# A change to a kernel

A Trainium2 kernel in Tile. Each change is traced through the code before it is run; then its result is given, and at the end why.

## The inputs

From the reference program:

~~~python
D_MODEL = 1024
BATCH = 1
SEQ = 1024
DEPTH = 1
CTX_LEN = 256
GRID_W = 64
EPS = 1e-6
N_MOD = 6
A_WIDTH = D_MODEL
A_GROUPS = 8
A_GROUP_DIM = A_WIDTH // A_GROUPS
A_CHUNK = 128
B_HEADS = 4
B_DK = D_MODEL // 2 // B_HEADS
B_DV = D_MODEL // B_HEADS
B_QK_WIDTH = B_HEADS * B_DK
B_V_WIDTH = B_HEADS * B_DV
GATE_RANK = 16
GATE_TEMP = 16.0
GLA_CHUNK = 64
D_FF = ((8 * D_MODEL // 3 + 255) // 256) * 256
IN_SIZES = (A_WIDTH, A_WIDTH, B_QK_WIDTH, B_QK_WIDTH, B_V_WIDTH, B_V_WIDTH,
            GATE_RANK, GATE_RANK, D_MODEL, D_MODEL)
kernel_name = "hybrid_gmlp_gla_diffusion_block"
_first_inputs = setup_inputs
_narrow_inputs = setup_inputs
~~~

The reference program's inputs, by name, type and shape:

~~~text
x: float32 [1, 1024, 1024]
c: float32 [1, 1024]
ctx: float32 [1, 256, 1024]
c_ctx: float32 [1024]
w_ada: float32 [1, 1024, 6144]
b_ada: float32 [1, 6144]
norm1_g: float32 [1, 1024]
w_in: float32 [1, 1024, 7200]
ln_v_g: float32 [1, 1024]
ln_v_b: float32 [1, 1024]
w_spatial: float32 [1, 8, 128, 128]
b_spatial: float32 [1, 8, 128]
w_alpha_f: float32 [1, 16, 512]
b_alpha_f: float32 [1, 512]
w_alpha_b: float32 [1, 16, 512]
b_alpha_b: float32 [1, 512]
gla_norm_g: float32 [1, 1024]
w_branch_a: float32 [1, 1024, 1024]
w_branch_b: float32 [1, 1024, 1024]
w_out: float32 [1, 1024, 1024]
norm2_g: float32 [1, 1024]
w_ffn_in: float32 [1, 1024, 5632]
w_ffn_out: float32 [1, 2816, 1024]
final_norm_g: float32 [1024]
~~~

## The kernel

This version passes the check below. Parts that the changes do not touch are left out, as marked.

~~~python
from contextlib import ExitStack
import concourse.bass as bass
import concourse.tile as tile
from concourse import mybir
from concourse.masks import make_identity
from concourse._compat import with_exitstack
F32 = mybir.dt.float32
F32R = mybir.dt.float32r
U32 = mybir.dt.uint32
AF = mybir.ActivationFunctionType
ALU = mybir.AluOpType
AX = mybir.AxisListType
PSUM = bass.MemoryType.PSUM
P = 128
T = 1024
TC = 256
D = 1024
KT = D // P
NT = T // P
NTC = TC // P
HEADS = 4
DV = 256
EPS = 1e-6
C_U, C_V, C_Q, C_K, C_VV, C_R, C_AF, C_GA, C_GB = 0, 1024, 2048, 2560, 3072, 4096, 5120, 5152, 6176
DFF = 2816
NF = DFF // P
@with_exitstack
def block_kernel(
    ctx: ExitStack,
    tc: tile.TileContext,
    x,
    c,
    ctx_in,
    c_ctx,
    w_ada,
    b_ada,
    norm1_g,
# ... lines 38 to 52 left out
    w_ffn_out,
    final_norm_g,
    out,
):
# ... lines 57 to 61 left out
    cst = ctx.enter_context(tc.tile_pool(name="cst", bufs=1))
    slots = ctx.enter_context(tc.tile_pool(name="slots", bufs=40))
    wraw = ctx.enter_context(tc.tile_pool(name="wraw", bufs=3))
    wspl = ctx.enter_context(tc.tile_pool(name="wspl", bufs=4))
    scope = ctx.enter_context(ExitStack())
    small = scope.enter_context(tc.tile_pool(name="small", bufs=2))
    dram = ctx.enter_context(tc.tile_pool(name="dram", bufs=1, space=bass.MemoryType.DRAM))
    psm = ctx.enter_context(tc.tile_pool(name="psm", bufs=4, space=PSUM))
    psg = ctx.enter_context(tc.tile_pool(name="psg", bufs=4, space=PSUM))
    uid = [0]
    def nm(s):
        uid[0] += 1
        return f"{s}_{uid[0]}"
    def slot(shape, dt=F32):
        return slots.tile(shape, dt, tag="s", name=nm("s"))
    def bank(shape=(P, 512)):
        return psm.tile(list(shape), F32, tag="m", name=nm("m"))
    def gbank(shape=(P, 512)):
        return psg.tile(list(shape), F32, tag="g", name=nm("g"))
    def f(ap):
        return ap.bitcast(F32)
    ident = cst.tile([P, P], F32, name="ident")
    make_identity(nc, ident)
    prow_c = cst.tile([16, P], F32, name="prow_c")
    nc.sync.dma_start(prow_c[0:8, :], c[0].rearrange("(k p) -> k p", p=P))
    nc.sync.dma_start(prow_c[8:16, :], c_ctx.rearrange("(k p) -> k p", p=P))
    prow = cst.tile([48, P], F32, name="prow")
# ... lines 89 to 94 left out
    for n2 in range(2):
        nc.gpsimd.dma_start(brow[n2], b_ada[0:1, n2 * 1024:(n2 + 1) * 1024])
    sel = cst.tile([1, 4], F32, name="sel")
    nc.vector.memset(sel[:, 0:2], 1.0)
    nc.vector.memset(sel[:, 2:4], 0.0)
    ones = cst.tile([P, P], F32, name="ones")
    nc.vector.memset(ones, 1.0)
    nhalf = cst.tile([P, 8], F32, name="nhalf")
    nc.vector.memset(nhalf, -0.5)
    mtmp = slot([P, 2, P])
    mask_up = cst.tile([P, P], U32, name="mask_up")
    mask_lo = cst.tile([P, P], U32, name="mask_lo")
    nc.gpsimd.affine_select(out=mtmp[:, 0, :], in_=ones, pattern=[[1, P]], compare_op=ALU.is_ge, fill=0.0, base=0, channel_multiplier=-1)
    nc.gpsimd.affine_select(out=mtmp[:, 1, :], in_=ones, pattern=[[-1, P]], compare_op=ALU.is_ge, fill=0.0, base=0, channel_multiplier=1)
    nc.vector.tensor_copy(mask_up, mtmp[:, 0, :])
    nc.vector.tensor_copy(mask_lo, mtmp[:, 1, :])
    gab = slot([P, KT, 32])
    nc.gpsimd.dma_start(gab, w_in[:, C_AF:C_AF + 32].rearrange("(k p) f -> p k f", p=P))
    wg = slot([P, 512])
    nc.gpsimd.memset(wg, 0.0)
    for d, wa in enumerate((w_alpha_f[0], w_alpha_b[0])):
        for q in range(3):
            nc.gpsimd.dma_start(wg[64 * d + 16 * q:64 * d + 16 * q + 16, :], wa)
    wsc = slot([P, 2, 512], F32R)
    wgt, scanm = wsc[:, 0, :], wsc[:, 1, :]
    sm = slot([P, 512])
    nc.gpsimd.memset(sm, 1.0)
    nc.gpsimd.memset(sm.rearrange("p (c t) -> p c t", t=64)[:, :, 0:1], 0.0)
    nc.gpsimd.tensor_copy(scanm, sm)
    attzt = slot([P, 2, 512])
    nc.gpsimd.memset(attzt, 0.0)
    attz = [attzt[:, i, :] for i in range(2)]
    ptp = gbank()
    nc.tensor.transpose(ptp[:, :16], prow_c, ident[:16, :16])
    cs = cst.tile([P, KT, 2], F32, name="cs")
# ... lines 130 to 133 left out
    cs4 = cst.tile([P, KT, 4], F32R, name="cs4")
    nc.vector.tensor_copy(cs4[:, :, 0:2], cs)
    nc.vector.tensor_sub(cs4[:, :, 2:4], cs, f(cs4[:, :, 0:2]))
    pcol = cst.tile([P, 48], F32, name="pcol")
    n1c, n2c, lngc, lnbc, glac = (pcol[:, 8 * i:8 * i + 8] for i in range(5))
    bac = (pcol[:, 40:44], pcol[:, 44:48])
    def rstd_of(ss, n, width):
        r = small.tile([P, 8], F32, tag="rstd", name=nm("rstd"), bufs=6)
        nc.vector.tensor_scalar(r[:, :n], ss, 1.0 / width, EPS, op0=ALU.mult, op1=ALU.add)
        nc.gpsimd.tensor_tensor(r[:, :n], r[:, :n], nhalf[:, :n], op=ALU.pow)
        return r
    def rms_scaled(xt, dst=None):
        if dst is None:
            dst = slot([P, D])
        ss = small.tile([P, 1], F32, tag="ss", name=nm("ss"), bufs=4)
        nc.scalar.activation(dst, xt, AF.Square, accum_out=ss)
        r = rstd_of(ss, 1, D)
        nc.vector.tensor_scalar(dst, xt, r[:, 0:1], None, op0=ALU.mult)
        return dst
    def modulate_T(xn_tiles, ks, dst, scale, shift, flip):
        n = P * len(xn_tiles)
        pt = gbank()
        for i, k in enumerate(ks):
            for j, xt in enumerate(xn_tiles):
                nc.tensor.transpose(pt[:, i * n + j * P:i * n + (j + 1) * P], xt[:, k * P:(k + 1) * P], ident)
        for i, k in enumerate(ks):
            src, hi_ap, lo_ap = pt[:, i * n:(i + 1) * n], dst(0, k), dst(1, k)
            raw = small.tile([P, 512], F32, tag="raw", name=nm("raw"), bufs=4)
            nc.scalar.activation(hi_ap, src, AF.Identity, bias=shift(k), scale=scale(k))
            nc.vector.tensor_scalar(raw[:, :n], src, scale(k), shift(k), op0=ALU.mult, op1=ALU.add)
            (nc.gpsimd if flip(k) else nc.vector).tensor_sub(lo_ap, raw[:, :n], f(hi_ap))
    class Fm:
        def __init__(self, halves=2):
            self.t = [[[] for _ in range(KT // 2)] for _ in range(2)]
            for _ in range(halves):
                self.more()
        def more(self):
            for part in range(2):
                for k in range(KT // 2):
                    self.t[part][k].append(slot([P, 2, 512], F32R))
        def get(self, part, k, t0, n):
            h, o = divmod(t0, 512)
            return self.t[part][k // 2][h][:, k % 2, o:o + n]
    def normed(xs, fm_get, scale, shift):
        for t0 in range(0, len(xs), 4):
            grp = xs[t0:t0 + 4]
            w = P * len(grp)
            each = 512 // w
            for k in range(0, KT, each):
                modulate_T(grp, range(k, k + each), lambda part, k: fm_get(part, k, t0 * P, w), scale, shift, lambda k: k % 2 == 1)
    hc = [[slot([P, 4, TC], F32R) for _ in range(2)] for _ in range(2)]
    def hc_get(part, k, t0, n):
        return hc[part][k // 4][:, k % 4, t0:t0 + n]
    lo_sub = [None]
    def split_w(raw, shape, pool=None):
        if pool is None:
            hi = wspl.tile(shape, F32R, tag="w", name=nm("whi"))
            lo = wspl.tile(shape, F32R, tag="w", name=nm("wlo"))
        else:
            hi, lo = slot(shape, F32R), slot(shape, F32R)
        nc.scalar.copy(hi, raw)
        lo_sub[0] = nc.vector.tensor_sub(lo, raw, f(hi)).ins
        return hi, lo
    def raw_w(shape):
        return wraw.tile(shape, F32, tag="r", name=nm("wr"))
    first = [None]
    def load_in_order(dst, src):
        if first[0] is None:
            first[0] = nc.sync.dma_start(dst, src).ins
        else:
            with tc.issue_after(first[0]):
                first[0] = nc.sync.dma_start(dst, src).ins
    nload = [0]
    def load_w(dst, src):
        nload[0] += 1
        if nload[0] <= 3:
            load_in_order(dst, src)
        else:
            with tc.issue_after(first[0]):
                nc.sync.dma_start(dst, src)
    def load_fm(w, c0):
        raw = raw_w([P, KT, P])
        load_w(raw, w[:, c0:c0 + P].rearrange("(k p) f -> p k f", p=P))
        return split_w(raw, [P, KT, P])
    PASS = ((0, 0), (0, 1), (1, 0))
    def mm_fm(ps, ws, get, t0, n, nk=KT):
        for k in range(nk):
            for i, (a, b) in enumerate(PASS):
                nc.tensor.matmul(ps, ws[a][:, k, :], get(b, k, t0, n), start=k == 0 and i == 0, stop=k == nk - 1 and i == 2)
    def tm_unit(w, c0, get, nt, evac):
        banks = [bank((P, 2, 256)) for _ in range(nt // 2)]
        for kh in range(2):
            raw = raw_w([P, 4, 256])
            load_w(raw, w[kh * 512:(kh + 1) * 512, c0:c0 + 256].rearrange("(k p) f -> p k f", p=P))
            ws = split_w(raw, [P, 4, 256])
            for tp, ps in enumerate(banks):
                for j in range(2):
                    for k in range(4):
                        for i, (a, b) in enumerate(PASS):
                            nc.tensor.matmul(
                                ps[:, j, :], get(b, 4 * kh + k, (2 * tp + j) * P, P), ws[a][:, k, :],
                                start=kh == 0 and j == 0 and k == 0 and i == 0, stop=kh == 1 and k == 3 and i == 2, skip_group_check=True,
                            )
                if kh == 1:
                    evac(ps, tp)
    def fm_unit(w, c0, get, evac, halves=(0, 1)):
        ws = load_fm(w, c0)
        for h in halves:
            ps = bank()
            mm_fm(ps, ws, get, h * 512, 512)
            evac(ps, h)
        return ws
    def rows_of(src, n):
        tiles = []
        for t in range(n):
            xt = slot([P, D])
            load_in_order(xt, src[t * P:(t + 1) * P, :])
            tiles.append(xt)
        return tiles
    pada = [bank((4, 512)) for _ in range(4)]
    for n2 in range(2):
        for h in range(2):
            nc.tensor.matmul(pada[2 * n2 + h], sel, brow[n2][:, h * 512:(h + 1) * 512], start=True, stop=False)
    graw = raw_w([P, KT, P])
    nc.vector.memset(graw, 0.0)
    for k in range(KT):
        for n2 in range(2):
            w = slot([P, 1024])
            load_in_order(w, w_ada[k * P:(k + 1) * P, n2 * 1024:(n2 + 1) * 1024])
            ws = split_w(w, [P, 1024], pool=True)
            for h in range(2):
                for a in range(2):
# ... lines 266 to 278 left out
    def aft_evac(dst, ps):
        nc.scalar.copy(dst, ps)
        for d in range(2):
            sl = slice(64 * d + 32, 64 * d + 64)
            nc.vector.tensor_sub(dst[sl], ps[sl], f(dst[sl]))
# ... lines 284 to 293 left out
    sh1 = cst.tile([P, 8, 2], F32, name="sh1")
    s1 = cst.tile([P, 8, 2], F32, name="s1")
# ... lines 296 to 302 left out
    msk = small.tile([P, 2, 2], F32, tag="msk", name="msk", bufs=1)
# ... lines 304 to 313 left out
    ps = bank()
# ... lines 315 to 321 left out
        ps = bank()
        mm_fm(ps[:, :TC], ws, hc_get, 0, TC)
        nc.scalar.copy(kc[:, h, :], ps[:, :TC])
        def evac(ps, tp, h=h):
            if h == 0:
                xl.extend(rows_of(x, NT))
                xl[:4] = [rms_scaled(t) for t in xl[:4]]
            for j in range(2):
                nc.scalar.copy(vc[j][:, h, :], ps[:, j, :])
# ... lines 331 to 336 left out
    def log_gates(d, pieces):
# ... lines 338 to 352 left out
        lt = small.tile([P, T // 64], F32, tag="lt", name=nm("lt"), bufs=4)
        nc.vector.tensor_copy(lt, e.rearrange("p (c t) -> p c t", t=64)[:, :, 63 if d == 0 else 0])
        return e, gt, lt
    def gates(d, pieces):
        e, gt, lt = log_gates(d, pieces)
        e4 = e.rearrange("p (s c t) -> p s c t", c=2, t=64)[:, :, d, :]
        l2 = lt.rearrange("p (s c) -> p s c", c=2)[:, :, d]
        nc.vector.tensor_sub(e4, e4, l2.unsqueeze(2).to_broadcast([P, NT, 64]))
        nc.scalar.activation(gt, e, AF.Exp, scale=1.0 / 16)
        nc.scalar.activation(e, e, AF.Exp, scale=-1.0 / 16)
        return lt, gt, e
    def kv_products(kmat, sls, vs):
        ptr = gbank()
        kt = small.tile([P, 2, P], F32, tag="kt", name=nm("kt"), bufs=2)
        for j, sl in enumerate(sls):
            nc.tensor.transpose(ptr[:, j * P:(j + 1) * P], kmat[:, sl], ident)
        nc.scalar.copy(kt[:, :len(sls), :], ptr[:, :P * len(sls)])
        pkv = gbank((P, 2, DV))
        for j, vt in enumerate(vs):
            nc.tensor.matmul(pkv[:, j, :], kt[:, j, :], vt, start=j == 0, stop=True, skip_group_check=True)
        return pkv
    def seq(n):
        return slice(n * P, (n + 1) * P)
    aft = slot([P, T], F32R)
    for h in range(2):
        ps = bank()
# ... lines 379 to 381 left out
    def gate_b(h):
        for fo in (2 * h, 2 * h + 1):
            def evac(ps, hf, fo=fo):
                sl = slice(hf * 512, (hf + 1) * 512)
                sr = small.tile([P, 512], F32, tag="raw", name=nm("sr"), bufs=4)
                nc.scalar.activation(sr, ps, AF.Silu)
                nc.vector.tensor_mul(braw[fo][:, sl], braw[fo][:, sl], sr)
            fm_unit(w_in, C_R + fo * P, hT.get, evac)
    def head_gates(h):
        eqs, eks, dec = [], [], []
        for d in range(2):
            lt, eq, ek = gates(d, [(h, aft[:, o:o + 512], o) for o in (0, 512)])
            eqs.append(eq)
            eks.append(ek)
            dc = small.tile([P, NT], F32, tag="dec", name=nm("dec"), bufs=4)
            nc.vector.tensor_add(dc[:, :NT - 1], lt[:, 1:2 * NT - 2:2], lt[:, 2:2 * NT:2])
            nc.vector.tensor_copy(dc[:, NT - 1:NT], lt[:, 0:1] if d == 0 else lt[:, 2 * NT - 1:2 * NT])
            nc.scalar.activation(dc, dc, AF.Exp, scale=1.0 / 16)
            dec.append(dc)
        return eqs, eks, dec
    def head_products(h, eqs, eks):
        def times(es, scale):
            def evac(ps, hf):
                for e in es:
                    sl = e[:, hf * 512:(hf + 1) * 512]
                    nc.vector.scalar_tensor_tensor(sl, ps, scale, sl, op0=ALU.mult, op1=ALU.mult)
            return evac
        v = [slot([P, 4, DV]) for _ in range(2)]
        tm_unit(w_in, C_VV + h * DV, hT.get, NT, lambda ps, tp: nc.scalar.copy(v[tp // 2][:, 2 * (tp % 2):2 * (tp % 2) + 2, :], ps))
        fm_unit(w_in, C_K + h * P, hT.get, times(eks, 1.0))
        fm_unit(w_in, C_Q + h * P, hT.get, times(eqs, float(P) ** -0.5))
        return v
    def head(h, qq, kk, dec, v, between):
        def vt(n):
            return v[n // 4][:, n % 4, :]
        last = [None]
        def in_order(emit):
            if last[0] is None:
                last[0] = emit().ins
            else:
                with tc.issue_after(last[0]):
                    last[0] = emit().ins
        store = [[slot([P, 4, DV]) for _ in range(2)] for _ in range(2)]
        def mst(d, n):
            return store[d][n // 4][:, n % 4, :]
# ... lines 427 to 432 left out
        def keys_T(d, ns):
            ptr = gbank()
            kt = small.tile([P, 2, P], F32, tag="kt", name=nm("kt"), bufs=2)
            def emit():
                for j, n in enumerate(ns):
                    r = nc.tensor.transpose(ptr[:, j * P:(j + 1) * P], kk[d][:, seq(n)], ident)
                return r
            in_order(emit)
            nc.scalar.copy(kt[:, :len(ns), :], ptr[:, :P * len(ns)])
            return kt
        def advance(d, ns, kt):
            pkv = gbank((P, 2, DV))
            def emit():
                for j, n in enumerate(ns):
                    r = nc.tensor.matmul(pkv[:, j, :], kt[:, j, :], vt(n), start=j == 0, stop=True, skip_group_check=True)
                return r
            in_order(emit)
            for j, n in enumerate(ns):
                n2 = n + 1 - 2 * d
                t = small.tile([P, DV], F32, tag="nst", name=nm("nst"), bufs=3)
                nc.vector.tensor_add(t, pkv[:, j, :], mst(d, n))
                nc.vector.tensor_scalar(mst(d, n2), t, dec[d][:, min(n, n2):min(n, n2) + 1], None, op0=ALU.mult)
        kts = []
        for i in range(len(groups) + 1):
            if i < len(groups):
                kts.append(keys_T(*groups[i]))
            if i >= 1:
                advance(*groups[i - 1], kts[i - 1])
        between()
        rb = [slot([P, T]) for _ in range(2)]
        def scores(hf):
            for d, mask in ((0, mask_up), (1, mask_lo)):
                pa = gbank((P, 4, P))
                def emit():
                    for j in range(4):
                        sl = seq(4 * hf + j)
                        r = nc.tensor.matmul(pa[:, j, :], kk[d][:, sl], qq[d][:, sl], start=j == 0, stop=True, skip_group_check=True)
                    return r
                in_order(emit)
                nc.vector.copy_predicated(
                    out=attz[d].rearrange("p (s i) -> p s i", i=P), mask=mask.unsqueeze(1).to_broadcast([P, 4, P]), data=pa
                )
            att = small.tile([P, 4, P], F32, tag="raw", name=nm("att"), bufs=4)
            nc.vector.tensor_add(att.rearrange("p s i -> p (s i)"), attz[0], attz[1])
            return att
        def outputs(jp, att):
            po = gbank((P, 2, DV))
            def emit():
                for j in range(2):
                    n = 2 * jp + j
                    nc.tensor.matmul(po[:, j, :], qq[1][:, seq(n)], mst(1, n), start=j == 0, stop=False, skip_group_check=True)
                    nc.tensor.matmul(po[:, j, :], qq[0][:, seq(n)], mst(0, n), start=False, stop=False, skip_group_check=True)
                for j in range(2):
                    n = 2 * jp + j
                    r = nc.tensor.matmul(po[:, j, :], att[:, n % 4, :], vt(n), start=False, stop=True, skip_group_check=True)
                return r
            in_order(emit)
            on = small.tile([P, 2, DV], F32, tag="raw", name=nm("on"), bufs=4)
            ss = small.tile([P, 2], F32, tag="ss2", name=nm("ss2"))
# ... lines 492 to 497 left out
        def outputs_T(jp, on):
            pt = gbank((P, 2, DV))
            def emit():
                for fo in range(2):
                    for j in range(2):
                        r = nc.tensor.transpose(pt[:, fo, j * P:(j + 1) * P], on[:, j, fo * P:(fo + 1) * P], ident)
                return r
            in_order(emit)
            for fo in range(2):
                nc.vector.tensor_scalar(rb[fo][:, 2 * jp * P:2 * (jp + 1) * P], pt[:, fo, :], glac[:, 2 * h + fo:2 * h + fo + 1], None, op0=ALU.mult)
        atts = [scores(0), scores(1)]
        ons = []
        for jp in range(5):
            if jp < 4:
                ons.append(outputs(jp, atts[jp // 2]))
            if jp >= 1:
                outputs_T(jp - 1, ons[jp - 1])
# ... lines 515 to 517 left out
    for d in range(2):
        ek, _, lt = log_gates(d, [(h, aftc, h * TC) for h in range(HEADS)])
        left = small.tile([P, 2 * NT], F32, tag="left", name=nm("left"), bufs=1)
# ... lines 521 to 523 left out
        ek3 = ek.rearrange("p (c t) -> p c t", t=64)
        nc.vector.tensor_sub(ek3, left.unsqueeze(2).to_broadcast([P, 2 * NT, 64]), ek3)
        nc.scalar.activation(ek, ek, AF.Exp, scale=1.0 / 16)
        nc.vector.tensor_mul(ek, ek, kc.rearrange("p h t -> p (h t)"))
        dc = small.tile([P, HEADS], F32, tag="dcc", name=nm("dcc"))
        nc.scalar.activation(dc, t2[:, :, d].rearrange("p (h n) -> p h n", n=NTC)[:, :, 1 - d], AF.Exp, scale=1.0 / 16)
        order = (0, 1) if d == 0 else (1, 0)
        for h in range(HEADS):
            pkv = kv_products(ek, [seq(2 * h + n) for n in order], [vc[n][:, h, :] for n in order])
            m = small.tile([P, DV], F32, tag="nst", name=nm("nst"), bufs=3)
# ... lines 534 to 536 left out
    for h in range(HEADS):
        now, ahead = ahead, None
        def between():
            global_next.append(head_gates(h + 1) if h + 1 < HEADS else None)
        global_next = []
        head(h, *now, v, between)
        ahead = global_next[0]
        if ahead:
            v = head_products(h + 1, *ahead[:2])
    def split_act(raw):
        hi, lo = slot([P, T], F32R), slot([P, T], F32R)
        nc.scalar.copy(hi, raw)
        nc.vector.tensor_sub(lo, raw, f(hi))
        return hi, lo
    bs = []
# ... lines 552 to 554 left out
    def act_get(lst):
        return lambda part, k, t0, n: lst[k][part][:, t0:t0 + n]
    def ada_cols(chunk, dst):
        acc = slot([P, D])
        nc.vector.memset(acc, 0.0)
        nc.gpsimd.dma_start(acc[0:1, :], b_ada[0:1, chunk * D:(chunk + 1) * D])
        for k in range(KT):
            w = raw_w([P, D])
# ... lines 563 to 565 left out
        for hf in range(2):
            pb = gbank((P, 4, P))
            nc.tensor.matmul(pb, ones, acc[:, hf * 512:(hf + 1) * 512], start=True, stop=True)
            t = small.tile([P, 4, P], F32, tag="raw", name=nm("adat"), bufs=4)
            nc.vector.tensor_mul(t, pb, ident.unsqueeze(1).to_broadcast([P, 4, P]))
            nc.vector.tensor_reduce(dst[:, 4 * hf:4 * hf + 4], t, axis=AX.X, op=ALU.add)
    def row_of(col):
        row = slot([P, D])
        for hf in range(2):
            pb = gbank((P, 4, P))
            for j in range(4):
                k = 4 * hf + j
                nc.tensor.matmul(pb[:, j, :], col[:, k:k + 1].to_broadcast([P, P]), ident, start=j == 0, stop=True, skip_group_check=True)
            nc.vector.tensor_copy(row[:, hf * 512:(hf + 1) * 512], pb.rearrange("p j i -> p (j i)"))
        return row
    mods = [cst.tile([P, 8], F32, name=f"mod{i}") for i in range(4)]
    ada = (step for i in range(4) for step in ada_cols(2 + i, mods[i]))
    y = []
    for fo in range(KT):
        sg = slot([P, T])
        fm_unit(w_in, C_GB + fo * P, hT.get, lambda ps, hf: nc.scalar.activation(sg[:, hf * 512:(hf + 1) * 512], ps, AF.Sigmoid))
        [next(ada, None) for _ in range(3 if fo else 0)]
        def evac(ps, hf):
            sl = slice(hf * 512, (hf + 1) * 512)
            nc.vector.tensor_mul(sg[:, sl], ps, sg[:, sl])
        fm_unit(w_branch_b, fo * P, act_get(bs), evac)
        [next(ada, None) for _ in range(2)]
        y.append(sg)
    next(ada, None)
    g1, sh2, s2, g2 = mods
    nc.vector.tensor_scalar(s2, s2, 1.0, None, op0=ALU.add)
    nc.vector.tensor_mul(s2, s2, n2c)
# ... lines 598 to 600 left out
    for hf in range(2):
        pt = gbank((P, 4, P))
        for j in range(4):
            nc.tensor.transpose(pt[:, j, :], wsp[:, 4 * hf + j, :], ident)
        nc.scalar.copy(wspT[:, 4 * hf:4 * hf + 4, :], pt)
    bsp = slot([P, 8, P])
    nc.gpsimd.dma_start(bsp.rearrange("p g q -> p (g q)"), b_spatial[0].rearrange("g q -> (g q)").partition_broadcast(P))
    for hf in range(2):
        pb = gbank((P, 4, P))
        nc.tensor.matmul(pb, ones, wspT[:, 4 * hf:4 * hf + 4, :], start=True, stop=True)
        for j in range(4):
            g = 4 * hf + j
            nc.vector.scalar_tensor_tensor(bsp[:, g, :], pb[:, j, :], lnbc[:, g:g + 1], bsp[:, g, :], op0=ALU.mult, op1=ALU.add)
    KH = NF // 2
    lh, rh = slice(0, 512), slice(512, 1024)
    wsum = [{n: dram.tile([P, 512], F32, name=f"ws{n}{k}", tag=f"ws{n}{k}") for n in ("T1", "T2", "T3", "T4")} for k in range(KH)]
    def weight_sums():
        for k in range(KH):
            top, low = slot([P, D]), slot([P, D])
            nc.sync.dma_start(top, w_ffn_out[k * P:(k + 1) * P, :])
            nc.sync.dma_start(low, w_ffn_out[(k + KH) * P:(k + KH + 1) * P, :])
            b11, b12, b21, b22 = top[:, lh], top[:, rh], low[:, lh], low[:, rh]
            nc.vector.tensor_sub(b12, b22, b12)
            nc.vector.tensor_add(b11, b12, b11)
# ... lines 625 to 631 left out
    stats = small.tile([P, NT, 4, 6], F32, tag="bst", name="bst", bufs=1)
    for gp in range(4):
        def evac(ps, tp):
            t = vg[gp][tp // 2][:, 2 * (tp % 2):2 * (tp % 2) + 2, :]
            nc.scalar.activation(t, ps, AF.Gelu)
            for j in range(2):
                nc.vector.bn_stats(stats[:, 2 * tp + j, gp, :], t[:, j, :])
        [next(wsums, None) for _ in range(3)]
        tm_unit(w_in, C_V + gp * 256, hT.get, NT, evac)
    mv = small.tile([P, NT, 2], F32, tag="mv", name="mv", bufs=1)
    for tt in range(NT):
        nc.vector.bn_aggr(mv[:, tt, :], stats[:, tt])
    r = rstd_of(mv[:, :, 1], NT, 1.0)
    shift = small.tile([P, NT], F32, tag="shift", name="shift", bufs=1)
    nc.vector.scalar_tensor_tensor(shift, mv[:, :, 0], -1.0, r, op0=ALU.mult, op1=ALU.mult)
    for gp in range(4):
        for tt in range(NT):
            t = vg[gp][tt // 4][:, tt % 4, :]
            if tt % 2:
                nc.scalar.activation(t, t, AF.Identity, bias=shift[:, tt:tt + 1], scale=r[:, tt:tt + 1])
            else:
                nc.vector.tensor_scalar(t, t, mv[:, tt, 0:1], r[:, tt:tt + 1], op0=ALU.subtract, op1=ALU.mult)
    as_ = [None] * KT
    late = {}
    for g in range(8):
        halves = []
        def evac(ps, hf):
            u = small.tile([P, 512], F32, tag="raw", name=nm("u"), bufs=4)
            nc.scalar.activation(u, ps, AF.Gelu)
            halves.append(u)
        fm_unit(w_in, C_U + g * P, hT.get, evac)
        if g < 4:
            as_[g] = slot([P, T], F32R), slot([P, T], F32R)
        elif g < 7:
            late[g] = slot([P, T])
        for hf in range(2):
            pm = gbank((P, 4, P))
            for j in range(4):
                nc.tensor.matmul(
                    pm[:, j, :], vg[g // 2][hf][:, j, (g % 2) * P:(g % 2) * P + P], wspT[:, g, :], start=j == 0, stop=True, skip_group_check=True
                )
            mx = small.tile([P, 4, P], F32, tag="raw", name=nm("mx"), bufs=4)
            nc.vector.scalar_tensor_tensor(mx, pm, lngc[:, g:g + 1], bsp[:, g, :].unsqueeze(1).to_broadcast([P, 4, P]), op0=ALU.mult, op1=ALU.add)
            mx = mx.rearrange("p s i -> p (s i)")
            sl = slice(hf * 512, (hf + 1) * 512)
            a = late[g][:, sl] if g in late else mx
            nc.vector.tensor_mul(a, halves[hf], mx)
            halves[hf] = a
        if g == 7:
            for i, u in late.items():
                as_[i] = split_act(u)
            as_[g] = slot([P, T], F32R), slot([P, T], F32R)
        if g not in late:
            for hf, a in enumerate(halves):
                hi, lo = (t[:, hf * 512:(hf + 1) * 512] for t in as_[g])
                nc.scalar.copy(hi, a)
                nc.vector.tensor_sub(lo, a, f(hi))
    def gate_a(fo):
        sg = []
        def evac(ps, hf):
            sg.append(small.tile([P, 512], F32, tag="raw", name=nm("sg"), bufs=4))
            nc.scalar.activation(sg[hf], ps, AF.Sigmoid)
        fm_unit(w_in, C_GA + fo * P, hT.get, evac)
        return sg
    def out_weights(n):
        cols = slice(n * 512, (n + 1) * 512)
        parts = []
        for kp in range(KT // 2):
            raw = raw_w([P, 2, 512])
            nc.sync.dma_start(raw, w_out[kp * 256:(kp + 1) * 256, cols].rearrange("(k p) f -> p k f", p=P))
            (nc.vector if kp % 2 else nc.gpsimd).tensor_mul(raw, raw, g1r[:, cols].unsqueeze(1).to_broadcast([P, 2, 512]))
            parts.append(split_w(raw, [P, 2, 512], pool=True))
        return parts
    nxt = gate_a(0)
    for fo in range(KT):
        sg, nxt = nxt, gate_a(fo + 1) if fo + 1 < KT else None
        if fo + 2 == KT:
            g1r = row_of(g1)
        def evac(ps, hf):
            sl = slice(hf * 512, (hf + 1) * 512)
            nc.vector.tensor_mul(sg[hf], ps, sg[hf])
            nc.vector.tensor_add(y[fo][:, sl], y[fo][:, sl], sg[hf])
        fm_unit(w_branch_a, fo * P, act_get(as_), evac)
        if fo + 2 == KT:
            wo = out_weights(0)
    yF = Fm()
    for hf in range(2):
        for k in range(KT):
            hi, lo = (yF.get(part, k, hf * 512, 512) for part in range(2))
            nc.scalar.copy(hi, y[k][:, hf * 512:(hf + 1) * 512])
            nc.vector.tensor_sub(lo, y[k][:, hf * 512:(hf + 1) * 512], f(hi))
    def pe(ins):
        return tc.keep_in_program_order(ins)
    x2d = [dram.tile([P, D], F32, name=f"x2d{tt}", tag=f"x2d{tt}") for tt in range(NT)]
    x2, xns = [], []
    def project(n, tt, wo):
        cols = slice(n * 512, (n + 1) * 512)
        if n == 0:
            xt = slot([P, D])
            nc.sync.dma_start(xt, x[tt * P:(tt + 1) * P, :])
            x2.append(xt)
        xt = x2[tt]
        ps = bank()
        for k in range(KT):
            for i, (a, b) in enumerate(PASS):
                pe(nc.tensor.matmul(ps, yF.get(b, k, tt * P, P), wo[k // 2][a][:, k % 2, :], start=k == 0 and i == 0, stop=k == KT - 1 and i == 2))
        nc.vector.tensor_add(xt[:, cols], xt[:, cols], ps)
        if n == 1:
            xn = slot([P, D])
            rms_scaled(xt, xn)
            xns.append(xn)
            nc.sync.dma_start(x2d[tt], xt)
    blk = [[None, None], [None, None]]
    def block_T(t, get_bank):
        for j in range(2):
            blk[j][t] = [slot([P, 2, 512]) for _ in range(2)]
        for k in range(KT):
            pt = get_bank()
            for i in range(4):
                pe(nc.tensor.transpose(pt[:, i * P:(i + 1) * P], xns[4 * t + i][:, k * P:(k + 1) * P], ident))
            dst = blk[k // 4][t][(k % 4) // 2][:, k % 2, :]
            if k % 2:
                nc.vector.tensor_scalar(dst, pt, s2[:, k:k + 1], sh2[:, k:k + 1], op0=ALU.mult, op1=ALU.add)
            else:
                nc.scalar.activation(dst, pt, AF.Identity, bias=sh2[:, k:k + 1], scale=s2[:, k:k + 1])
    def parts_of(raw, shape=(P, 2, 512)):
        hi, lo = slot(list(shape), F32R), slot(list(shape), F32R)
        nc.scalar.copy(hi, raw)
        nc.vector.tensor_sub(lo, raw, f(hi))
        return hi, lo
    def combined(op, xs, ys, eng):
        out = []
        for i, (a, b) in enumerate(zip(xs, ys)):
            o = slot([P, 2, 512])
            getattr(eng[i], op)(o, a, b)
            out.append(o)
        return out
    def moving(tiles):
        return [parts_of(t) for t in tiles]
    for tt in range(NT):
        project(0, tt, wo)
    wo = out_weights(1)
    for tt in range(6):
        project(1, tt, wo)
    block_T(0, gbank)
    op_t = {}
    op_t["B11"], op_t["B21"] = moving(blk[0][0]), moving(blk[1][0])
# ... lines 779 to 781 left out
    small = ctx.enter_context(tc.tile_pool(name="small2", bufs=2, reuse_waits="tile"))
    def weights(fi, which=(0, 1)):
        got = []
        for i in which:
            w = raw_w([P, KT, P])
            nc.sync.dma_start(w, w_ffn_in[:, i * DFF + fi * P:i * DFF + (fi + 1) * P].rearrange("(k p) f -> p k f", p=P))
            got.append(w)
        return got
    def weights_a(va):
        hi, lo = split_w(va, [P, KT, P])
        return {"A11": (hi[:, 0:4, :], lo[:, 0:4, :]), "A12": (hi[:, 4:8, :], lo[:, 4:8, :])}
    def weights_s(va, ga, ops, eng):
        a11, a12, a21, a22 = va[:, 0:4, :], va[:, 4:8, :], ga[:, 0:4, :], ga[:, 4:8, :]
        s32, s14 = slot([P, 2, 4, P]), slot([P, 2, 4, P])
        nc.vector.tensor_sub(s32[:, 0], a11, a21)
        nc.vector.tensor_sub(s32[:, 1], a22, s32[:, 0])
        eng.tensor_add(s14[:, 0], s32[:, 1], a11)
        eng.tensor_sub(s14[:, 1], a12, s32[:, 1])
        hi, lo = parts_of(s32, (P, 2, 4, P))
        ops["S3"], ops["S2"] = ((hi[:, i], lo[:, i]) for i in range(2))
        hi, lo = parts_of(s14, (P, 2, 4, P))
        ops["S1"], ops["S4"] = ((hi[:, i], lo[:, i]) for i in range(2))
        both = slot([P, 2, 4, P], F32R)
        nc.scalar.copy(both[:, 0], a22)
        nc.vector.tensor_sub(both[:, 1], a22, f(both[:, 0]))
        ops["A22"] = both[:, 0], both[:, 1]
    def product(ps, wts, mov, start):
        for k in range(4):
            for i, (a, b) in enumerate(PASS):
                pe(nc.tensor.matmul(ps, wts[a][:, k, :], mov[k // 2][b][:, k % 2, :], start=start and k == 0 and i == 0, stop=k == 3 and i == 2, skip_group_check=True))
    actd = [dram.tile([P, T], F32, name=f"actd{fi}", tag=f"actd{fi}") for fi in range(NF)]
    def tmp(s):
        return small.tile([P, 512], F32, tag="ev", name=nm(s), bufs=6)
    def first(q):
        q["A"] = gbank()
        product(q["A"], q["ops"]["A11"], op_t["B11"], True)
        q["p1"] = tmp("p1")
        nc.scalar.copy(q["p1"], q["A"])
    def second(q):
        product(q["A"], q["ops"]["A12"], op_t["B21"], False)
    def rest(q, fi, mid=None):
        ops, p1 = q["ops"], q["p1"]
        X, Y, q7, u3 = bank(), bank(), tmp("q7"), tmp("u3")
        product(X, ops["S3"], op_t["T3"], True)
        nc.scalar.copy(q7, X)
        if mid:
            mid()
        product(X, ops["S2"], op_t["T2"], False)
        nc.vector.tensor_add(u3, X, p1)
        nc.gpsimd.tensor_sub(q7, u3, q7)
        product(Y, ops["S1"], op_t["T1"], True)
        nc.vector.tensor_add(u3, Y, u3)
        nc.scalar.activation(u3, u3, AF.Silu)
        product(X, ops["A22"], op_t["T4"], False)
        nc.vector.tensor_add(p1, X, p1)
        nc.scalar.activation(p1, p1, AF.Silu)
        nc.vector.tensor_mul(p1, p1, q["A"])
        nc.sync.dma_start(actd[fi][:, 0:512], p1)
        product(Y, ops["S4"], op_t["B22"], False)
        nc.vector.tensor_add(q7, Y, q7)
        nc.vector.tensor_mul(q7, q7, u3)
        nc.sync.dma_start(actd[fi][:, 512:1024], q7)
    EARLY = 4
    quads = []
    for fi in range(0, EARLY, 2):
        pair = [{"ops": weights_a(*weights(fi + i, (0,)))} for i in range(2)]
        for q in pair:
            first(q)
        if fi == 0:
            block_T(1, bank)
        for q in pair:
            second(q)
        quads += pair
    b11, b21, b12, b22 = blk[0][0], blk[1][0], blk[0][1], blk[1][1]
    dve = (nc.vector, nc.vector)
    t3 = combined("tensor_sub", b22, b12, dve)
    op_t["T3"] = moving(t3)
    t2 = combined("tensor_add", t3, b11, dve)
    op_t["T2"] = moving(t2)
    weights_s(*weights(0), quads[0]["ops"], nc.vector)
    op_t["T1"] = moving(combined("tensor_sub", b12, b11, dve))
    op_t["T4"] = moving(combined("tensor_sub", b21, t2, dve))
    op_t["B22"] = moving(b22)
    for fi in range(NF):
        if fi < EARLY:
            if fi:
                weights_s(*weights(fi), quads[fi]["ops"], nc.vector)
            rest(quads[fi], fi)
        else:
            va, ga = weights(fi)
            q = {"ops": weights_a(va)}
            weights_s(va, ga, q["ops"], nc.gpsimd)
            first(q)
            rest(q, fi, lambda: second(q))
    g2r = row_of(g2)
    sk = [slot([P, 2, 512]) for _ in range(KH // 2 + 1)]
    def act_q(k, t):
        return actd[k][:, rh if t else lh]
    def w_q(k, n):
        return w_ffn_out[k * P:(k + 1) * P, rh if n else lh]
    nraw = [0]
    def raw_tile(*srcs):
        nraw[0] += 1
        t = raw_w([P, 2, 512]) if nraw[0] % 2 else wspl.tile([P, 2, 512], F32, tag="w", name=nm("wr2"))
        for i, src in enumerate(srcs):
            nc.sync.dma_start(t[:, i, :], src)
        return t
    def operands(name, k):
        k2 = k + KH
        s = sk[k // 2][:, k % 2, :]
        if name == "P1":
            return raw_tile(act_q(k, 0), w_q(k, 0))
        if name == "P2":
            return raw_tile(act_q(k2, 0), w_q(k2, 0))
        if name == "P7":
            t, r = raw_tile(act_q(k, 0), wsum[k]["T3"]), tmp("a21")
            nc.sync.dma_start(r, act_q(k, 1))
            nc.vector.tensor_sub(t[:, 0, :], t[:, 0, :], r)
            nc.scalar.copy(s, t[:, 0, :])
        elif name == "P6":
            t = raw_tile(act_q(k2, 1), wsum[k]["T2"])
            nc.vector.tensor_sub(t[:, 0, :], t[:, 0, :], s)
            nc.scalar.copy(s, t[:, 0, :])
        elif name == "P5":
            t = raw_tile(act_q(k, 0), wsum[k]["T1"])
            nc.vector.tensor_add(t[:, 0, :], t[:, 0, :], s)
        elif name == "P4":
            t = raw_tile(act_q(k2, 1), wsum[k]["T4"])
        else:
            t = raw_tile(act_q(k2, 0), w_q(k2, 1))
            nc.vector.tensor_sub(t[:, 0, :], t[:, 0, :], s)
        return t
    def prepared(name):
        t = operands(name, 0)
        for k in range(KH):
            t, now = operands(name, k + 1) if k + 1 < KH else None, t
            yield parts_of(now)
    def quarter(name, banks, start):
        for k, o in enumerate(prepared(name)):
            for tt in range(4):
                for i, (a, b) in enumerate(PASS):
                    pe(nc.tensor.matmul(banks[tt], o[b][:, 0, tt * P:(tt + 1) * P], o[a][:, 1, :], start=start and k == 0 and i == 0, stop=k == KH - 1 and i == 2, skip_group_check=True))
    def four():
        t = [slot([P, 2, 512]) for _ in range(2)]
        return [t[i // 2][:, i % 2, :] for i in range(4)]
    A, X = [gbank() for _ in range(4)], [bank() for _ in range(4)]
    quarter("P1", A, True)
    p1 = four()
    for tt in range(4):
        nc.scalar.copy(p1[tt], A[tt])
    quarter("P7", X, True)
    q7 = four()
    for tt in range(4):
        nc.scalar.copy(q7[tt], X[tt])
    quarter("P2", A, False)
    fin = []
    fng, junkt = slot([P, D]), slot([P, 2, 512])
    junk = junkt[:, 0, :]
    nc.gpsimd.dma_start(fng, final_norm_g.partition_broadcast(P))
    def residual(tt):
        xt = slot([P, D])
        nc.sync.dma_start(xt, x2d[tt])
        fin.append(xt)
    def join(xt, sl, src):
        t = tmp("gj")
        nc.vector.tensor_mul(t, src, g2r[:, sl])
        nc.vector.tensor_add(xt[:, sl], xt[:, sl], t)
    for tt in range(4):
        residual(tt)
        join(fin[tt], lh, A[tt])
    quarter("P6", X, False)
    u3 = four()
    for tt in range(4):
        nc.vector.tensor_add(u3[tt], X[tt], p1[tt])
        nc.vector.tensor_sub(q7[tt], u3[tt], q7[tt])
        nc.vector.tensor_mul(q7[tt], q7[tt], g2r[:, rh])
        nc.vector.tensor_add(fin[tt][:, rh], fin[tt][:, rh], q7[tt])
    Y = [gbank() for _ in range(4)]
    quarter("P5", Y, True)
    def finish(tt):
        xt = fin[tt]
        ss = small.tile([P, 2], F32, tag="ss", name=nm("ss"), bufs=4)
        for i, sl in enumerate((lh, rh) if tt < 4 else (rh, lh)):
            nc.scalar.activation(junk, xt[:, sl], AF.Square, accum_out=ss[:, i:i + 1])
        nc.vector.tensor_add(ss[:, 0:1], ss[:, 0:1], ss[:, 1:2])
        r = rstd_of(ss[:, 0:1], 1, D)
        for sl in (lh, rh):
            nc.vector.scalar_tensor_tensor(xt[:, sl], xt[:, sl], r[:, 0:1], fng[:, sl], op0=ALU.mult, op1=ALU.mult)
            nc.sync.dma_start(out[tt * P:(tt + 1) * P, sl], xt[:, sl])
    for tt in range(4):
        residual(4 + tt)
        nc.vector.tensor_add(u3[tt], Y[tt], u3[tt])
        join(fin[4 + tt], rh, u3[tt])
    quarter("P4", X, False)
    for tt in range(4):
        nc.vector.tensor_add(p1[tt], X[tt], p1[tt])
        join(fin[4 + tt], lh, p1[tt])
        finish(4 + tt)
    o = list(prepared("P3"))
    for tt in range(4):
        for k in range(KH):
            for i, (a, b) in enumerate(PASS):
                pe(nc.tensor.matmul(Y[tt], o[k][b][:, 0, tt * P:(tt + 1) * P], o[k][a][:, 1, :], start=False, stop=k == KH - 1 and i == 2, skip_group_check=True))
        join(fin[tt], rh, Y[tt])
        finish(tt)
_INS = [
    "x", "c", "ctx", "c_ctx", "w_ada", "b_ada", "norm1_g", "w_in", "ln_v_g", "ln_v_b", "w_spatial", "b_spatial",
    "w_alpha_f", "b_alpha_f", "w_alpha_b", "b_alpha_b", "gla_norm_g", "w_branch_a", "w_branch_b", "w_out",
    "norm2_g", "w_ffn_in", "w_ffn_out", "final_norm_g",
]
_OUTS = [((1, 1024, 1024), "float32")]
def kernel(**inputs):
    import numpy as _np
    import concourse.bacc as _bacc
    import concourse.tile as _tile
    from concourse import mybir as _mybir
    from concourse.bass_utils import run_bass_kernel_spmd as _run
    nc = _bacc.Bacc("TRN2", target_bir_lowering=False, num_devices=1)
    arrays, args = {}, []
    for name in _INS:
        a = _np.ascontiguousarray(inputs[name])
        arrays[f"in_{name}_dram"] = a
        args.append(nc.dram_tensor(f"in_{name}_dram", a.shape, _mybir.dt.from_np(a.dtype), kind="ExternalInput").ap())
    for i, (shape, dtype) in enumerate(_OUTS):
        dt = _mybir.dt.from_np(_np.dtype(dtype))
        args.append(nc.dram_tensor(f"out_{i}_dram", shape, dt, kind="ExternalOutput").ap())
    with _tile.TileContext(nc) as tc:
        block_kernel(tc, *args)
    r = _run(nc, [arrays], core_ids=[0])
    got = tuple(r.results[0][f"out_{i}_dram"] for i in range(len(_OUTS)))
    return got[0]
~~~

## The check

Each version is built for the chip and then run in the instruction-level simulator with its race detector on. The run must end, and the outputs must be finite and agree with the reference within bounds. A version can fail by a data race, a semaphore race, a deadlock, NaN or inf, wrong values, a read of memory that it has not written, or a refusal by the build. The simulator fills memory that was never written with NaN and refuses most reads of bytes that still belong to an earlier tile. Tile gives a tile its slot at its first write; tiles of one tag take their slots in the order in which the code first writes them, while other ready work may be reordered; a deadlock over slots is found when the kernel is built. The race detector takes semaphore waits and drains, with what follows from them, as order. Queue order serves between TensorE's matmuls and transposes, except in the row-tile case below; on another engine it does not order a compute instruction's write after an earlier compute instruction's read, whatever the distance. It also counts as data races, when nothing orders them, two engines on one PSUM bank and 32-partition quadrant, reads included; two matmuls from different row tiles of one tiling mode into one bank and quadrant; and two Pool instructions in which different Q7 cores both read or both write the same 16 partitions, the cores being counted from each operand's start partition. A wait on an engine's compute instruction covers its earlier compute instructions. Most reads of SBUF or PSUM bytes last written under another tensor's name are refused, padding included.

## Change 1, to the kernel above

~~~diff
--- before.py
+++ after.py
@@ -1,3 +1,4 @@
+import itertools
 from contextlib import ExitStack
 import concourse.bass as bass
 import concourse.tile as tile
@@ -699,7 +700,6 @@
         for kp in range(KT // 2):
             raw = raw_w([P, 2, 512])
             nc.sync.dma_start(raw, w_out[kp * 256:(kp + 1) * 256, cols].rearrange("(k p) f -> p k f", p=P))
-            (nc.vector if kp % 2 else nc.gpsimd).tensor_mul(raw, raw, g1r[:, cols].unsqueeze(1).to_broadcast([P, 2, 512]))
             parts.append(split_w(raw, [P, 2, 512], pool=True))
         return parts
     nxt = gate_a(0)
@@ -735,7 +735,9 @@
         for k in range(KT):
             for i, (a, b) in enumerate(PASS):
                 pe(nc.tensor.matmul(ps, yF.get(b, k, tt * P, P), wo[k // 2][a][:, k % 2, :], start=k == 0 and i == 0, stop=k == KT - 1 and i == 2))
-        nc.vector.tensor_add(xt[:, cols], xt[:, cols], ps)
+        t = small.tile([P, 512], F32, tag="raw", name=nm("g1p"), bufs=4)
+        nc.vector.tensor_mul(t, ps, g1r[:, cols])
+        nc.vector.tensor_add(xt[:, cols], xt[:, cols], t)
         if n == 1:
             xn = slot([P, D])
             rms_scaled(xt, xn)
@@ -862,18 +864,6 @@
     op_t["T1"] = moving(combined("tensor_sub", b12, b11, dve))
     op_t["T4"] = moving(combined("tensor_sub", b21, t2, dve))
     op_t["B22"] = moving(b22)
-    for fi in range(NF):
-        if fi < EARLY:
-            if fi:
-                weights_s(*weights(fi), quads[fi]["ops"], nc.vector)
-            rest(quads[fi], fi)
-        else:
-            va, ga = weights(fi)
-            q = {"ops": weights_a(va)}
-            weights_s(va, ga, q["ops"], nc.gpsimd)
-            first(q)
-            rest(q, fi, lambda: second(q))
-    g2r = row_of(g2)
     sk = [slot([P, 2, 512]) for _ in range(KH // 2 + 1)]
     def act_q(k, t):
         return actd[k][:, rh if t else lh]
@@ -916,48 +906,41 @@
         for k in range(KH):
             t, now = operands(name, k + 1) if k + 1 < KH else None, t
             yield parts_of(now)
-    def quarter(name, banks, start):
-        for k, o in enumerate(prepared(name)):
+    gen, early = prepared("P1"), []
+    for fi in range(NF):
+        if fi < EARLY:
+            if fi:
+                weights_s(*weights(fi), quads[fi]["ops"], nc.vector)
+            rest(quads[fi], fi)
+        else:
+            va, ga = weights(fi)
+            q = {"ops": weights_a(va)}
+            weights_s(va, ga, q["ops"], nc.gpsimd)
+            first(q)
+            rest(q, fi, lambda: second(q))
+    def quarter(gen, banks, start, side=(), per=2):
+        side = list(side)
+        for k, o in enumerate(gen):
             for tt in range(4):
                 for i, (a, b) in enumerate(PASS):
                     pe(nc.tensor.matmul(banks[tt], o[b][:, 0, tt * P:(tt + 1) * P], o[a][:, 1, :], start=start and k == 0 and i == 0, stop=k == KH - 1 and i == 2, skip_group_check=True))
+            if k >= 1:
+                for _ in range(per):
+                    if side:
+                        side.pop(0)()
+        for s in side:
+            s()
     def four():
         t = [slot([P, 2, 512]) for _ in range(2)]
         return [t[i // 2][:, i % 2, :] for i in range(4)]
-    A, X = [gbank() for _ in range(4)], [bank() for _ in range(4)]
-    quarter("P1", A, True)
-    p1 = four()
-    for tt in range(4):
-        nc.scalar.copy(p1[tt], A[tt])
-    quarter("P7", X, True)
-    q7 = four()
-    for tt in range(4):
-        nc.scalar.copy(q7[tt], X[tt])
-    quarter("P2", A, False)
-    fin = []
-    fng, junkt = slot([P, D]), slot([P, 2, 512])
-    junk = junkt[:, 0, :]
-    nc.gpsimd.dma_start(fng, final_norm_g.partition_broadcast(P))
     def residual(tt):
         xt = slot([P, D])
         nc.sync.dma_start(xt, x2d[tt])
-        fin.append(xt)
+        return xt
     def join(xt, sl, src):
         t = tmp("gj")
         nc.vector.tensor_mul(t, src, g2r[:, sl])
         nc.vector.tensor_add(xt[:, sl], xt[:, sl], t)
-    for tt in range(4):
-        residual(tt)
-        join(fin[tt], lh, A[tt])
-    quarter("P6", X, False)
-    u3 = four()
-    for tt in range(4):
-        nc.vector.tensor_add(u3[tt], X[tt], p1[tt])
-        nc.vector.tensor_sub(q7[tt], u3[tt], q7[tt])
-        nc.vector.tensor_mul(q7[tt], q7[tt], g2r[:, rh])
-        nc.vector.tensor_add(fin[tt][:, rh], fin[tt][:, rh], q7[tt])
-    Y = [gbank() for _ in range(4)]
-    quarter("P5", Y, True)
     def finish(tt):
         xt = fin[tt]
         ss = small.tile([P, 2], F32, tag="ss", name=nm("ss"), bufs=4)
@@ -968,16 +951,46 @@
         for sl in (lh, rh):
             nc.vector.scalar_tensor_tensor(xt[:, sl], xt[:, sl], r[:, 0:1], fng[:, sl], op0=ALU.mult, op1=ALU.mult)
             nc.sync.dma_start(out[tt * P:(tt + 1) * P, sl], xt[:, sl])
-    for tt in range(4):
-        residual(4 + tt)
+    fin, got = {}, {}
+    def later(fn, *tiles):
+        return [lambda tt=tt: fn(tt) for tt in range(4)]
+    A, X = [gbank() for _ in range(4)], [bank() for _ in range(4)]
+    quarter(itertools.chain(early, gen), A, True)
+    g2r = row_of(g2)
+    p1 = four()
+    quarter(prepared("P7"), X, True, later(lambda tt: nc.scalar.copy(p1[tt], A[tt])), 1)
+    q7 = four()
+    quarter(prepared("P2"), A, False, later(lambda tt: nc.scalar.copy(q7[tt], X[tt])), 1)
+    fng, junkt = slot([P, D]), slot([P, 2, 512])
+    junk = junkt[:, 0, :]
+    nc.gpsimd.dma_start(fng, final_norm_g.partition_broadcast(P))
+    def c11(tt):
+        fin[tt] = residual(tt)
+        join(fin[tt], lh, A[tt])
+    quarter(prepared("P6"), X, False, later(c11), 1)
+    u3 = four()
+    Y = [gbank() for _ in range(4)]
+    def u3_of(tt):
+        nc.vector.tensor_add(u3[tt], X[tt], p1[tt])
+    def u2_of(tt):
+        nc.vector.tensor_sub(q7[tt], u3[tt], q7[tt])
+        join(fin[tt], rh, q7[tt])
+    quarter(prepared("P5"), Y, True, later(u3_of) + later(u2_of), 1)
+    def c22(tt):
+        fin[4 + tt] = residual(4 + tt)
         nc.vector.tensor_add(u3[tt], Y[tt], u3[tt])
         join(fin[4 + tt], rh, u3[tt])
-    quarter("P4", X, False)
-    for tt in range(4):
+    quarter(prepared("P4"), X, False, later(c22), 1)
+    def c21(tt):
         nc.vector.tensor_add(p1[tt], X[tt], p1[tt])
         join(fin[4 + tt], lh, p1[tt])
         finish(4 + tt)
-    o = list(prepared("P3"))
+    side = later(c21)
+    o = []
+    for k, parts in enumerate(prepared("P3")):
+        o.append(parts)
+        if k >= 2 and side:
+            side.pop(0)()
     for tt in range(4):
         for k in range(KH):
             for i, (a, b) in enumerate(PASS):
~~~

### Trace

1. The diff, hunk by hunk.
 - `import itertools` is added.
 - `out_weights`: the multiply of `raw` by `g1r` goes. `raw` (tag "r") now goes from its DMA straight to `split_w`.
 - `project`: a new tile `t` (pool `small`, tag "raw", [P, 512]) takes `ps * g1r[:, cols]`, and `xt` adds `t`.
 - The `fi` loop moves below `prepared`, after `gen, early = prepared("P1"), []`. `g2r = row_of(g2)` leaves its place after that loop.
 - `quarter` takes a generator and a list of side closures.
 - `residual` returns its tile. The P1, P7, P2, P6, P5, P4, P3 sequence is rewritten with evacuations as side work. `g2r = row_of(g2)` now follows `quarter(itertools.chain(early, gen), A, True)`.

2. `out_weights` and `project`: is the arithmetic the same? Before, column j of `w_out` was multiplied by g1[j]. Now the product's column j is multiplied by `g1r[:, cols]`, with `cols` the same slice of 512. `row_of` fills [P, 1024], every partition holding the row, so y@(w·g1) equals (y@w)·g1 up to rounding. `g1r` is written at `fo + 2 == KT`, before the first `project`. Closed by `nc.vector.tensor_copy(row[:, hf * 512:...` over hf 0 and 1.

3. Operands of the new multiply: `t` is SBUF, `ps` PSUM, `g1r` SBUF, on VectorE. The Trainium skill's PSUM page allows a VectorE instruction at most one tensor input from PSUM, and this one has exactly one. All start at partition 0. The add that follows reads `t` on the same engine; it is a read after write through a tile, and Tile emits the wait. Closed as legal.

4. Does the longer life of `g1r` exhaust the 40 slots of tag "s"? In project(0, ·): yF 16, `wo` 8, x2 up to 8, `g1r` 1, so 33. `out_weights(1)` would make 41 while all of the first `wo` lives, but those 8 are released after project(0, 7), which comes earlier and needs nothing from the second set.
 After project(1, 0..5) and `block_T(0, gbank)`: yF half 0 has its last reader at tt=3, so 8 remain; `wo` 8, x2 2, xns 2 (xns 0 to 3 are finished with), blk 4, `g1r` 1, so 25. `moving` of two lists adds 8, giving 33. This closes with room. Lines 779 to 781 are left out.

5. Tag "raw" in `small`, four bufs: `t` is written, read once by the following add, then free. The earlier sg tiles end in the branch loop. No holder waits on a later tile. Closed.

6. Moving the `fi` loop: does `prepared("P1")` run early and read `actd` before it is written? It is a generator; the call runs nothing. `early` stays empty, so `itertools.chain(early, gen)` starts the body at `quarter`, after the `fi` loop has written every `actd[fi]`. The definitions of `sk`, `operands` and `prepared` above the loop emit no instruction; `sk` gets slots at its first write in P7. Closed by `yield parts_of(now)`.

7. `later(fn, *tiles)`: `lambda tt=tt: fn(tt)` binds tt 0 to 3. In `quarter`, k=0 emits matmuls only; k=1, 2, 3, 4 pop one closure each with per=1. P5 has eight closures, popped at k=1..8: u3_of 0..3, then u2_of 0..3. With KH=11 the last trip is k=10, so every list is empty before the end. Closed.

8. Data order of the quarters. P7 writes X while `p1` copies A; P2 then accumulates into A, after the copies in code. P2's side copies X into `q7`; P6 accumulates into X afterwards. P6's side `c11` reads A, complete after P2. P5's side reads X, complete after P6; P4 writes X after that. P4's side `c22` reads Y, complete after P5; P3 accumulates into Y later. `c21` reads X after P4. Each pair is a tracked dependence on one tile, and the bank being written differs from the bank being read in each overlap. The values match the old sequence: `u2_of` multiplies by g2r inside `join`, as the old explicit multiply did.

9. PSUM slots around the moved `row_of(g2)`. The pool is `psg`, `bufs=4`, and every `gbank` has tag "g". The code is:
 `A, X = [gbank() for _ in range(4)], [bank() for _ in range(4)]`
 `quarter(itertools.chain(early, gen), A, True)`
 `g2r = row_of(g2)`
 Inside `row_of`: `pb = gbank((P, 4, P))`, once per hf, first written by a matmul. Question: which "g" slot can `pb` take?

10. Slots by hand. The last `fi` trip leaves `q["A"]`, released after `nc.vector.tensor_mul(p1, p1, q["A"])`. In quarter P1 at k=0, tt=0..3 the matmuls first write A[0], A[1], A[2], A[3]: four slots of four. Tiles of one tag are first written in code order, so `pb` for hf=0 comes fifth, after all of A.

11. When does an A bank come free? Its accessors are the P1 matmuls, the `p1` copies (P7's side), the P2 matmuls (`quarter(prepared("P2"), A, False, ...)`), and finally `join(fin[tt], lh, A[tt])` in `c11`. That join is `nc.vector.tensor_mul(t, src, g2r[:, sl])`: it reads A[tt] and `g2r` together. The earliest release of any A bank therefore needs `g2r[:, lh]`.

12. What does `g2r[:, lh]` need? `nc.vector.tensor_copy(row[:, hf * 512:(hf + 1) * 512], ...)` at hf=0, which reads `pb`, which needs a "g" slot, which needs an A bank released. The chain closes: pb(hf=0) → slot of A[0] → c11(0) join → g2r → pb(hf=0).

13. Can anything break the cycle? `bank` uses the separate pool `psm` with tag "m", so its slots do not serve. Placing `row_of` ahead of A's first writes is barred by the first-write order of the tag, even though its operands `g2` and `ident` are ready long before. In the old code `row_of(g2)` stood before `A`, its two banks were copied out, and A followed; the move is what creates the cycle. A does not give its banks back between P1 and P2, because P2 continues accumulating in the same tiles with `start=False`.

14. Remaining places. Y's four `gbank` tiles are first written in P5, after `c11` in P6, so they would be fine by themselves. In the P3 loop `o` takes 22 slots, with fin 8, p1 2, `sk` 6 and three others near 41, but `side.pop(0)()` from k=2 finishes fin 4..7 and `sk` tiles end as P3 consumes them; this would probably fit. `later(c21)` has four closures, popped at k=2..5. No other fault shows.

15. Weighing: the arithmetic, operands and bank order hold. The one fault is the slot cycle of steps 9 to 12. It does not depend on timing, and it is met while the build gives out slots, before any value is computed. The forecast is a deadlock over the "g" PSUM slots, found at build, with `row_of(g2)` waiting for a bank of A whose release waits for `g2r`.

Verdict before the run: it deadlocks (chance of passing: 3 in 100).

### Result

The version deadlocked.

~~~text
DeadlockException: Deadlock detected!
Tile wr_1810_12171 (needed by I-12172, InstDMACopy from kernel.py::877) is waiting for a slot of tag 'r' of pool 'wraw' (bufs=3); all of that tag's slots are held by wr_1786_12029, wr_1794_12076, wr_1802_12124.
Tile wr2_1814_12194 (needed by I-12195, InstDMACopy from kernel.py::877) is waiting for a slot of tag 'w' of pool 'wspl' (bufs=4); all of that tag's slots are held by wr2_1784_12022, wr2_1790_12052, wr2_1798_12100, wr2_1806_12148.
Tile g_1780_12008 (needed by I-12009, InstMatmult from kernel.py::579) is waiting for a slot of tag 'g' of pool 'psg' (bufs=4); all of that tag's slots are held by g_1738_11790, g_1739_11791, g_1740_11792, g_1741_11793.
If the tiles on a line above must be live at the same time, raise bufs= for their tag or give some of them another tag.
  line 1021, in kernel: with _tile.TileContext(nc) as tc:
~~~

## Trying a fix

Steps 9 to 12 found it: g_1780_12008, waiting in `psg`, is `pb` of `row_of(g2)`; its four holders g_1738 to g_1741 are `A`. The "r" and "w" lines are P7 loads held up behind it. `row_of(g2)` must run before `A`'s first writes.

~~~diff
--- before.py
+++ after.py
@@ -956,6 +956,6 @@
         return [lambda tt=tt: fn(tt) for tt in range(4)]
     A, X = [gbank() for _ in range(4)], [bank() for _ in range(4)]
+    g2r = row_of(g2)
     quarter(itertools.chain(early, gen), A, True)
-    g2r = row_of(g2)
     p1 = four()
     quarter(prepared("P7"), X, True, later(lambda tt: nc.scalar.copy(p1[tt], A[tt])), 1)
~~~

Both `pb` banks are now first written before `A` and freed by their copies, which need nothing from `A`. `g2r` holds its "s" slot through P1 as well, where few others live. The tightest place is P3: 22 parts, 8 `fin`, 2 `p1`, 6 `sk` and 3 others make 41 of 40, but `c21` needs no further "s" slot to finish `fin` 4 to 7, so slots come free. A fault hidden in the later quarters is possible but unlikely. Chance of passing: 92 in 100.

The patched version passed the check.

The pass confirms the cycle over the "g" slots and shows that the later quarters fit, P3 included; it says nothing of a chip, where the patched version was not run. The patch cures the fault: `row_of(g2)` again stands before `A`'s first writes. It gives up only the new place of that call, between P1 and P7; the side closures and the moved `fi` loop stay.

## Why change 1 failed

The rule is stated under the check: tiles of one tag are first written in code order, so a later tile cannot go ahead of tiles that hold every slot. If the last reader of each holder needs that later tile's result, no slot comes free. Before the change, `g2r = row_of(g2)` stood ahead of `A`, and its banks were copied out first.

On a chip. The build stops while the instructions are being ordered, so no program exists and nothing reaches a chip.

The trace in hindsight. Steps 9 to 12 decided it, and they hold.

The trace did not foresee the "r" and "w" waits. They likely follow from tag "s": `row` cannot be first written without `pb`, and the parts of P7 come after `row` in that tag's order.

Step 14 hedged with "this would probably fit": 22 + 8 + 2 + 6 + 3 = 41 against 40 slots, less what is released on the way. The patched version keeps those P3 lines and passes, so they fit. The same pass settles the space argument of step 4. No step of the finding rested on left-out lines.

To carry over. When a helper that takes a PSUM slot is moved past the first writes of long-lived tiles of the same tag, count the tag's slots and, where those tiles hold all of them, ask whether the release of every holder waits, directly or through other work, for the helper's result. One holder that can be released without it is enough for a helper that takes one slot at a time.
